# A change to a kernel

A Trainium2 kernel in raw Bass. Each change is traced through the code before it is run; then its result is given, and at the end why.

## The inputs

From the reference program:

~~~python
D_MODEL = 1024
BATCH = 1
SEQ = 512
DEPTH = 1
CTX_LEN = 256
GRID_W = 64
D_MIX = D_MODEL
RW_WIDTH = D_MIX // 2
RW_HEAD = 64
RW_HEADS = RW_WIDTH // RW_HEAD
DECAY_LORA = 64
AAA_LORA = 64
MLA_WIDTH = D_MIX - RW_WIDTH
MLA_HEADS = 8
QK_NOPE = 64
QK_ROPE = 32
QK_DIM = QK_NOPE + QK_ROPE
V_HEAD = MLA_WIDTH // MLA_HEADS
Q_LORA = 384
KV_LORA = 256
AXIS_DIM = QK_ROPE // 2
ROPE_THETA = 10000.0
Q_BLOCK = 128
NORM_EPS = 1e-6
LNX_EPS = 64e-5
ATTN_SCALE = QK_DIM ** -0.5
N_SHIFT = 3 * RW_WIDTH + 2 * DECAY_LORA + 2 * AAA_LORA
MLA_LAT = Q_LORA + KV_LORA + QK_ROPE
D_IN = N_SHIFT + RW_WIDTH + MLA_LAT + MLA_WIDTH
SPLITS = (N_SHIFT, N_SHIFT + RW_WIDTH, N_SHIFT + RW_WIDTH + MLA_LAT)
DEPTH_2 = 4
N_MIXERS = 3
HEAD_DIM = 64
MIX_WIDTH = D_MODEL
A_HEADS = 16
A_KV_HEADS = 4
A_GROUP = A_HEADS // A_KV_HEADS
A_IN = A_HEADS * HEAD_DIM + 2 * A_KV_HEADS * HEAD_DIM + MIX_WIDTH
B_HEADS = MIX_WIDTH // HEAD_DIM
WIN_H = 8
WIN_W = 16
C_HEADS = MIX_WIDTH // (2 * HEAD_DIM)
def setup_inputs(seed=0):
    out = dict(first_inputs(seed))
    for name, value in second_inputs(seed + 1).items():
        if name != "x":
            out[name + "_2"] = value
    return out
def setup_inputs(seed=0):
    import zlib
    import numpy as np
    out = dict(_drawn_inputs(seed))
    spreads = {}
    factors = {'ada_b': 3.98,
     'norm_g': 3.642,
     'rw_w2': 8.0,
     'rw_a0': 8.0,
     'rw_kk': 7.687,
     'rw_ka': 8.0,
     'rw_lnx_g': 8.0,
     'rw_lnx_b': 8.0,
     'mla_q_norm_g': 8.0,
     'mla_kv_norm_g': 8.0,
     'mla_w_uq': 4.961,
     'norm_g_2': 8.0,
     'ada_b_2': 7.901,
     'a_q_g_2': 8.0,
     'a_k_g_2': 8.0,
     'b_q_g_2': 8.0,
     'b_k_g_2': 8.0,
     'b_rpb_2': 8.0,
     'c_q_g_2': 8.0,
     'c_k_g_2': 8.0,
     'c_lam_q1_2': 64.0,
     'c_lam_k1_2': 64.0,
     'c_lam_q2_2': 7.788,
     'c_lam_k2_2': 22.007,
     'c_subln_g_2': 8.0}
    for name, (base, spread) in spreads.items():
        noise = np.random.default_rng([zlib.crc32(name.encode()), seed]).standard_normal(out[name].shape)
        drawn = base * np.exp(spread * noise) if base else spread * noise
        out[name] = jnp.asarray(drawn.astype(out[name].dtype))
    for name, factor in factors.items():
        out[name] = (out[name] * factor).astype(out[name].dtype)
    return out
~~~

## The kernel

This version passes the check below. Parts that the changes do not touch are left out, as marked.

~~~python
import math
from dataclasses import dataclass
from contextlib import ExitStack, contextmanager
import numpy as np
import concourse.bass as bass
from concourse import mybir
F32 = mybir.dt.float32
ALU = mybir.AluOpType
ACT = mybir.ActivationFunctionType
AX = mybir.AxisListType.X
P = 128
D = 1024
KT = D // P
SEQ, CTX = 512, 256
XT, CT = SEQ // P, CTX // P
NT = XT + CT
TOK = SEQ + CTX
GRID = 64
EPS = 1e-6
WCOLS = 512
# ... lines 21 to 46 left out
MASKS = ["up", "low", "up_i", "low_i"] + [f"up{m}" for m in LEVELS] + [f"low{m}" for m in LEVELS] + ["eye"]
# ... lines 48 to 96 left out
    def tick(self, n=1):
        self.count += n
        return self.sem, n
    def now(self):
        return self.sem, self.count
    def at(self, n):
        return self.sem, self.base + n
# ... lines 104 to 109 left out
        self.through = []
# ... lines 111 to 152 left out
    def counter(self, name):
        if name not in self.counters:
            self.counters[name] = Counter(self.stack.enter_context(self.nc.semaphore(name)))
        return self.counters[name]
    def bank(self, i, n=1):
        return self.psum[:, 512 * i:512 * (i + n)]
# ... lines 159 to 190 left out
def init_stage(pr):
# ... lines 192 to 197 left out
    with pr.stage() as (block, local):
        @block.sync
        def _(sync):
            sync.dma_start(pr.par[:, :], a["params"]).then_inc(*params_loaded.tick(16))
            sync.dma_start(pr.eye[:, :], a["eye"]).then_inc(*eye_loaded.tick(16))
# ... lines 203 to 233 left out
    last = {}
# ... lines 235 to 243 left out
        last[v] = done
# ... lines 245 to 251 left out
def mod_operands(pr, dve, silu_w, pick, block, step, chunks=1):
# ... lines 253 to 259 left out
    at = 2 * (chunks - 1 - c)
# ... lines 261 to 269 left out
        last = pe.matmul(ps[:, n * f:n * f + n], rows[:, P * f:P * f + P], pick[:, :], start=True, stop=True)
# ... lines 271 to 276 left out
def begin_stage(pr, out_t, bias_col, g_col):
    multiplied, copied, turned, operands = (pr.counter(s) for s in (
        "mod_multiplied", "mod_copied", "mod_turned", "mod_operands"))
    squared, rooted, scaled, flipped, moved_a, moved_v, chained, modulated = (pr.counter(n) for n in (
        "norm_squared", "norm_rooted", "norm_scaled", "norm_turned", "norm_moved_a", "norm_moved_v", "norm_chained",
        "norm_modulated"))
    with pr.stage() as (block, local):
# ... lines 284 to 293 left out
        def _(pe):
            def flip(i):
                pe.wait_ge(*scaled.at(i + 1))
# ... lines 297 to 335 left out
        def _(act):
# ... lines 337 to 345 left out
            def move(i):
                act.wait_ge(*flipped.at(i + 1))
                act.activation(out_t[:, 4:KT, P * i:P * i + P],
                               pr.bank(2 * (i % 2) + 1).rearrange("p (f t) -> p f t", f=4), ACT.Copy).then_inc(*moved_a.tick())
            def copy_rows(c):
# ... lines 351 to 353 left out
                act.activation(rows[:, c % 2, :], pr.bank(4 + c % 2), ACT.Copy).then_inc(*copied.tick())
# ... lines 355 to 383 left out
        def _(dve):
            def scale(i):
# ... lines 386 to 388 left out
                dve.tensor_scalar(xn[:, i % 2, :], pr.X[:, i, :], root[:, i:i + 1], None, ALU.mult).then_inc(*scaled.tick())
# ... lines 390 to 433 left out
def layer_in_stage(pr, layer, kind, ctx_out, q_t, k_t, v_s, z_s, follow=None):
# ... lines 435 to 442 left out
    units = []
# ... lines 444 to 468 left out
    with pr.stage() as (block, local):
# ... lines 470 to 473 left out
        at = 2 * WCOLS + (2 * NT * 64 if rope else 2 * 64)
# ... lines 475 to 605 left out
        def _(act):
            zs = 0
            def move(j):
# ... lines 609 to 620 left out
                act.activation(dst, src, ACT.Copy).then_inc(*moved.tick())
            def take_first(x):
# ... lines 623 to 625 left out
                act.activation(p1, part_of(2 * (plain + x), 0), ACT.Copy).then_inc(*p1_out.tick())
            def read_unit(i):
# ... lines 628 to 639 left out
                elif ck == "v":
                    act.activation(v_dst(t, part), ps(i), ACT.Copy).then_inc(*v_copied.tick())
                else:
                    if zs >= 2:
                        act.wait_ge(*z_gated.at(zs - 1))
                    act.activation(z_s[:, t, WCOLS * part:WCOLS * part + WCOLS], ps(i)[:, :], ACT.Copy, scale=0.5)
                    act.activation(tanh_z[:, zs % 2, :], ps(i)[:, :], ACT.Tanh, scale=0.5).then_inc(*z_read.tick())
# ... lines 647 to 674 left out
        def _(pool):
# ... lines 676 to 700 left out
            def cross_of(i):
# ... lines 702 to 705 left out
                pool.wait_ge(*tables.at(table_order.index(g) + 1))
# ... lines 707 to 761 left out
        def _(dve):
            steps = 0
            zs = 0
# ... lines 765 to 801 left out
            def gained(j):
# ... lines 803 to 810 left out
                dve.wait_ge(*tables.at(table_order.index(g) + 1))
# ... lines 812 to 840 left out
            def gate_of(i):
                nonlocal zs
                c, ck, part, t = units[i]
                dve.wait_ge(*z_read.at(zs + 1))
                zv = z_s[:, t, WCOLS * part:WCOLS * part + WCOLS]
                dve.scalar_tensor_tensor(zv, tanh_z[:, zs % 2, :], 1.0, zv, ALU.add, ALU.mult)\
                    .then_inc(*z_gated.tick())
                zs += 1
# ... lines 849 to 932 left out
def pair_units(pairs):
    units, groups = [], []
    for pair in pairs:
        tiles, group = pair["tiles"], len(groups)
        if pair["joined"]:
            for x in range(2):
                units.append(dict(group=group, at=2 * P * x, joined=True, rows=64, tiles=tiles[2 * x:2 * x + 2]))
        else:
            for x, tile in enumerate(tiles):
                units.append(dict(group=group, at=P * x, joined=False, **tile))
        groups.append(dict(dst=pair["dst"], last=len(units) - 1, z=[t["z"] for t in tiles]))
    return units, groups
def pair_attention(pr, local, pairs, next_mod, spare=None, entry=None):
    (scored, maxed, exped, filled, taken_a, taken_v, summed, scaled, mixed, finished, operands) = (
        pr.counter(s) for s in (
            "at_scored", "at_maxed", "at_exped", "at_turned", "at_moved_a", "at_moved_v", "at_chained", "at_weighted",
# ... lines 949 to 954 stand in the diff
    SIDE, OUT = pr.bank(6), pr.bank(7)
    rows_at = {(2 * c + 2 if n_pairs > 12 else c): c for c in range(6 if next_mod else 0)}
    columns_at = max(rows_at, default=-2) + 1
    gates_at = {g["last"] // 2: x for x, g in enumerate(groups)}
    if spare is None:
        prob = local("prob", [P, 2, 2, TOK])
        prob_t = entry.free[:, 0:24 * P].rearrange("p (x q) -> p x q", x=24)
    else:
        flat = pr.h_t[:, :, :].rearrange("p k t -> p (k t)")
        prob = flat[:, 0:4 * TOK].rearrange("p (u m k) -> p u m k", u=2, m=2)
        prob_t = spare[:, 0:24 * P].rearrange("p (x q) -> p x q", x=24)
    gate_t = local("gate_t", [P, SEQ])
# ... lines 967 to 971 left out
        silu_w, pick = local("silu_wide", [P, KT, 42]), local("pick_rows", [P, 12])
    def joined(i):
        return units[i]["joined"]
    def half_place(m):
        return pr.bank(3 * m, 3)
# ... lines 977 to 997 stand in the diff
            pe.wait_ge(*taken_v.at(steps_before(p) + e + 1))
        def score(i, m, a, b):
            unit = units[i]
            if joined(i):
                tile = unit["tiles"][a // CTX]
                return pe.matmul(score_at(i, m)[:, a:b], tile["q"][m], tile["k"][m], start=True, stop=True)
            return pe.matmul(score_at(i, m)[:, a:b], unit["q"][m], unit["k"][m][:, a:b], start=True, stop=True)
        def score_pair(p):
            c, d = 2 * p, 2 * p + 1
# ... lines 1007 to 1015 stand in the diff
                return
            if p:
# ... lines 1018 to 1047 stand in the diff
        def side_free(p):
            before = [c for at, c in rows_at.items() if at < p]
            if before:
                pe.wait_ge(*rows_taken.at(max(before) + 1))
            if 0 <= columns_at < p:
                pe.wait_ge(*columns_out.at(1))
        def turn_pair(p):
            a, b = 2 * p, 2 * p + 1
# ... lines 1056 to 1086 stand in the diff
                return
            kts = unit["keys"] // P
# ... lines 1089 to 1095 stand in the diff
            if done:
                pe.wait_ge(*gate_out.at(max(done) + 1))
        def sum_rows(p):
            w = pr.weights.get(pe)
            if rows_at[p] == 0:
                pe.wait_ge(*operands.at(2))
            side_free(p)
            wait_gates_out(p)
            mod_row_sums(pe, SIDE, silu_w, w, rows_at[p], 6).then_inc(*rows_done.tick())
# ... lines 1105 to 1112 left out
        if entry:
            entry.second_place(pe)
            pe.wait_ge(*exped.at(2))
            score_alone(1)
        for p in range(n_pairs):
# ... lines 1118 to 1123 left out
                sum_rows(p)
            do_mix(2 * p)
            do_mix(2 * p + 1)
            if p == columns_at:
                side_free(p)
                wait_gates_out(p)
# ... lines 1130 to 1136 stand in the diff
                for t in range(2):
                    cols, x = slice(CTX * t, CTX * t + CTX), 2 * m + t
                    last = act.activation(prob[:, i % 2, m, cols], score_at(i, m)[:, cols], ACT.Exp,
                                          bias=neg_max[:, i % 4, x:x + 1], accum_out=total[:, i % 4, x:x + 1])
                last.then_inc(*exped.tick())
                return
            keys = units[i]["keys"]
            act.activation(prob[:, i % 2, m, 0:keys], score_at(i, m), ACT.Exp, bias=neg_max[:, i % 4, m:m + 1],
                           accum_out=total[:, i % 4, m:m + 1]).then_inc(*exped.tick())
        def take_step(p, e):
            act.wait_ge(*filled.at(steps_before(p) + e + 1))
            if p:
                act.wait_ge(*mixed.at(2 * p))
            dst, src = step_out(0, e)
            act.activation(dst, src, ACT.Copy).then_inc(*taken_a.tick())
# ... lines 1152 to 1165 stand in the diff
                act.activation(pr.mod_sums[:, :, :].rearrange("p (c f) v -> p c f v", c=6),
                               SIDE[:, 0:48].rearrange("p (f c v) -> p c f v", c=6, v=2), ACT.Copy)\
                    .then_inc(*columns_out.tick())
            for e in range(steps(p)):
                take_step(p, e)
            if p in gates_at:
# ... lines 1172 to 1189 stand in the diff
            dve.wait_ge(*exped.at(2 * i + 2))
            if i >= 4:
                dve.wait_ge(*scaled.at(i - 3))
            sums = slice(0, 4 if joined(i) else 2)
            dve.reciprocal(inv[:, i % 4, sums], total[:, i % 4, sums]).then_inc(*summed.tick())
        def take_step(p, e):
            dve.wait_ge(*filled.at(steps_before(p) + e + 1))
            if p:
                dve.wait_ge(*mixed.at(2 * p))
            dst, src = step_out(1, e)
            dve.tensor_copy(dst, src).then_inc(*taken_v.tick())
        def finish(group):
            dve.wait_ge(*mixed.at(groups[group]["last"] + 1))
            dve.wait_ge(*gate_out.at(group + 1))
            dst = groups[group]["dst"]
            out, gate = OUT, gate_t[:, :]
            if units[groups[group]["last"]]["joined"]:
# ... lines 1207 to 1228 stand in the diff
                    beside_second()
                if next_mod:
                    mod_operands(pr, dve, silu_w, pick, 1, operands, 6)
                do_inverse(0)
                do_inverse(1)
            if p in rows_at:
                c = rows_at[p]
                dve.wait_ge(*rows_done.at(c + 1))
                mod_take(dve, mod_rows[:, :], SIDE, c, rows_taken.at(max(c, 1))).then_inc(*rows_taken.tick())
        finish(len(groups) - 1)
    def gpsimd(pool):
        if entry:
            entry.gates(pool)
        for i in range(n):
            pool.wait_ge(*summed.at(i + 1))
            if joined(i):
# ... lines 1245 to 1248 left out
                last.then_inc(*scaled.tick())
                continue
            z = units[i]["z"].rearrange("p (m f) -> p m f", m=2)
            pool.tensor_tensor(z, z, wide(inv[:, i % 4, 0:2], 2, 64), ALU.mult).then_inc(*scaled.tick())
# ... lines 1253 to 1282 left out
def window_pairs(q_t, k_t, v_s, v_mixed, z_s):
    pairs = []
    for j in range(8):
        rows = [slice(64 * m, 64 * m + 64) for m in range(2)]
        head = [slice(64 * (2 * j + m), 64 * (2 * j + m + 1)) for m in range(2)]
        tiles = [dict(window=None, keys=CTX, q=[q_t[s, j, P * t:P * t + P] for s in rows],
                      k=[[k_t[s, j, SEQ:TOK]] for s in rows],
                      v=[[v_s[:, x, h] for x in range(XT, NT)] for h in head],
                      z=z_s[:, t, P * j:P * j + P]) for t in range(XT, NT)]
        pairs.append(dict(pair=j, tiles=tiles, dst=q_t[:, j, SEQ:TOK], shape=lambda x: x))
    for j in range(8):
# ... lines 1294 to 1296 left out
        for t in range(XT):
# ... lines 1298 to 1305 left out
            ks = [near[m] + [k_t[rows[m], j, SEQ:TOK]] for m in range(2)]
            v_near, x = {0: (v_s, 0), 1: (v_mixed, 0), 2: (v_mixed, 1), 3: (v_s, 2)}[t]
            vs = [[v_near[:, x, h], v_near[:, x + 1, h], v_s[:, XT, h], v_s[:, XT + 1, h]] for h in head]
            tiles.append(dict(window=WINDOW_KIND[t], keys=2 * CTX, q=qs, k=ks, v=vs, z=z_s[:, t, P * j:P * j + P]))
# ... lines 1310 to 1313 left out
def window_attention(pr, local, entry, q_t, k_t, v_s, z_s):
    (scored, biased, maxed, exped, filled, emptied, summed, scaled, mixed, finished, operands) = (
        pr.counter(s) for s in (
            "at_scored", "at_weighted", "at_maxed", "at_exped", "at_turned", "at_moved_a", "at_chained", "at_combined",
            "at_mixed", "at_stored", "mod_operands"))
# ... lines 1319 to 1322 left out
    prob_t = scratch[:, 3 * D:5 * D].rearrange("p (u x q) -> p u x q", u=2, x=8)
    pairs = window_pairs(q_t, k_t, v_s, v_mixed, z_s)
    units, groups = [], []
    for pair in pairs:
        for col, tile in enumerate(pair["tiles"]):
            units.append(dict(group=len(groups), pair=pair["pair"], col=col, last=col == len(pair["tiles"]) - 1, **tile))
# ... lines 1329 to 1331 left out
    SPARE, OUT = pr.bank(6), pr.bank(7)
    steps = range(-3, n + 1)
    rows_at = {4 + 2 * c: c for c in range(6)}
    mod_cols_at = max(rows_at)
    def kts(i):
        return units[i]["keys"] // P
    def parts(i):
        return -(-2 * kts(i) // 4)
    fills = {}
    for i in steps:
        for g in range(parts(i) if 0 <= i < n else 0):
            fills["probs", i, g] = len(fills) + 1
        if 1 <= i and units[i - 1]["last"]:
            fills["gate", units[i - 1]["group"]] = len(fills) + 1
# ... lines 1346 to 1353 left out
        return emptied.at(max((x for x in spare_users if x < at), default=0))
    final_unit = {table_of(i): i for i in range(first_x, n)}
    prob, prob2 = local("prob", [P, 3, 2 * CTX]), entry.free[:, 0:4 * CTX].rearrange("p (u k) -> p u k", u=2)
    gate_t = entry.late[0][:, 0:SEQ]
# ... lines 1358 to 1366 left out
    def score(i, m):
        return pr.bank(2 * (i % 3) + m)[:, 0:units[i]["keys"]]
# ... lines 1369 to 1374 left out
    def tensor(pe, part):
        def do_score(i):
            if i >= 3:
                pe.wait_ge(*emptied.at(fills["probs", i - 3, parts(i - 3) - 1]))
            if i in rows_at:
# ... lines 1380 to 1384 left out
                pr.weights.release(scored.at(2 * i + 2))
            sizes = [CTX] if i < first_x else [P, P, CTX]
            for a, size in enumerate(sizes):
                at = sum(sizes[:a])
                for m in range(2):
                    last = pe.matmul(score(i, m)[:, at:at + size], units[i]["q"][m], units[i]["k"][m][a],
                                     start=True, stop=True)
                    if a == len(sizes) - 1:
                        last.then_inc(*scored.tick())
        def do_turn(i):
            pe.wait_ge(*exped.at(2 * i + 2))
            for g in range(parts(i)):
                for x in range(4):
                    kt, m = 2 * g + x // 2, x % 2
                    last = pe.transpose(turned(i, g)[:, P * x:P * x + P], prob_of(i, m)[:, P * kt:P * kt + P],
                                        pr.eye[:, :])
                last.then_inc(*filled.tick())
        def do_mix(i):
            group, col = units[i]["group"], units[i]["col"]
            if i == first_x:
                pe.wait_ge(*blended.at(6))
            if col == 0 and group:
                pe.wait_ge(*finished.at(group))
            for kt in range(kts(i)):
                if kt % 2 == 0:
                    pe.wait_ge(*emptied.at(fills["probs", i, kt // 2]))
                for m in range(2):
                    last = pe.matmul(OUT[64 * m:64 * m + 64, P * col:P * col + P], units[i]["v"][m][kt],
                                     prob_t[:, i % 2, 2 * kt + m, :], start=(kt == 0), stop=(kt == kts(i) - 1))
            last.then_inc(*mixed.tick())
        def do_gate(group):
            at = fills["gate", group]
            pe.wait_ge(*scaled.at(groups[group]["last"] + 1))
            pe.wait_ge(*before(at))
            for x, z in enumerate(groups[group]["z"]):
                last = pe.transpose(SPARE[:, P * x:P * x + P], z, pr.eye[:, :])
# ... lines 1421 to 1428 left out
        for i in range(n + 1):
# ... lines 1430 to 1433 left out
            if i >= 1:
                if units[i - 1]["last"]:
                    do_gate(units[i - 1]["group"])
                do_mix(i - 1)
            if i == mod_cols_at:
                pe.wait_ge(*maxed.at(2 * max(rows_at) + 2))
# ... lines 1440 to 1443 left out
    def scalar(act, part):
        def do_exp(i, m):
            act.wait_ge(*maxed.at(2 * i + m + 1))
            old = i - 2 if m else i - 3
            if old >= 0:
                act.wait_ge(*filled.at(fills["probs", old, parts(old) - 1]))
            act.activation(prob_of(i, m)[:, 0:units[i]["keys"]], score(i, m), ACT.Exp, bias=neg_max[:, i % 4, m:m + 1],
                           accum_out=total[:, i % 4, m:m + 1]).then_inc(*exped.tick())
        def take_turned(i, g):
# ... lines 1453 to 1455 left out
            act.activation(prob_t[:, i % 2, 4 * g:4 * g + 4, :], turned(i, g).rearrange("p (x q) -> p x q", q=P),
                           ACT.Copy).then_inc(*emptied.tick())
        def take_gate(group):
            act.wait_ge(*filled.at(fills["gate", group]))
            if group:
                act.wait_ge(*finished.at(group))
            width = P * len(groups[group]["z"])
            act.activation(gate_t[:, 0:width], SPARE[:, 0:width], ACT.Copy).then_inc(*emptied.tick())
        if part == "first":
            for i in range(2):
                do_exp(i, 0)
                do_exp(i, 1)
# ... lines 1468 to 1471 left out
        for i in range(n + 1):
# ... lines 1473 to 1475 left out
            if 1 <= i and units[i - 1]["last"]:
                take_gate(units[i - 1]["group"])
            if i == mod_cols_at:
                act.wait_ge(*filled.at(fills["mod_cols"]))
                act.activation(pr.mod_sums[:, :, :].rearrange("p (c f) v -> p c f v", c=6),
                               SPARE[:, 0:48].rearrange("p (f c v) -> p c f v", c=6, v=2), ACT.Copy)\
# ... lines 1482 to 1485 left out
    def vector(dve, part, beside_second=None):
        def do_max(i, m):
            dve.wait_ge(*scored.at(2 * i + m + 1))
            if i >= first_x:
                dve.wait_ge(*masked.at(2 * table_of(i) + m + 1))
                near = score(i, m)[:, 0:256]
                dve.tensor_tensor(near, near, table(table_of(i))[:, m, :], ALU.add).then_inc(*biased.tick())
                dve.wait_ge(*biased.at(biased_by(i) + m - 1))
            last = dve.tensor_reduce(neg_max[:, i % 4, m:m + 1], score(i, m), AX, ALU.max, negate=True)
            if i in rows_at:
                half = slice(256 * m, 256 * m + 256)
                last = mod_take(dve, mod_rows[:, half], beside(i, m), rows_at[i], maxed.at(2 * i - 2))
            last.then_inc(*maxed.tick())
        def do_inverse(i):
            dve.wait_ge(*exped.at(2 * i + 2))
            if i >= 4:
                dve.wait_ge(*scaled.at(i - 3))
            dve.reciprocal(inv[:, i % 4, :], total[:, i % 4, :]).then_inc(*summed.tick())
        def finish(group):
            dve.wait_ge(*mixed.at(groups[group]["last"] + 1))
            dve.wait_ge(*emptied.at(fills["gate", group]))
            width, shape = P * len(groups[group]["z"]), groups[group]["shape"]
            dve.tensor_tensor(groups[group]["dst"], shape(OUT[:, 0:width]), shape(gate_t[:, 0:width]), ALU.mult)\
                .then_inc(*finished.tick())
# ... lines 1510 to 1536 left out
    def gpsimd(pool):
# ... lines 1538 to 1553 left out
        def scale(i):
            pool.wait_ge(*summed.at(i + 1))
            z = units[i]["z"].rearrange("p (m f) -> p m f", m=2)
            pool.tensor_tensor(z, z, wide(inv[:, i % 4, :], 2, 64), ALU.mult).then_inc(*scaled.tick())
# ... lines 1558 to 1602 left out
def out_homes(local, tiles, z_s, k_t, v_s):
    def flat(x):
        return x[:, :, :].rearrange("p a b -> p (a b)")
    keys, values = flat(k_t), flat(v_s)
    wide_keys = k_t.shape[1] == KT
    size = KT // 2 * WCOLS // 2
# ... lines 1609 to 1617 left out
def out_sevens(pr, tiles, m_t, homes):
# ... lines 1619 to 1660 left out
    def seven_products(pe, c, p, w, beside=lambda at: None):
# ... lines 1662 to 1673 left out
        pe.wait_ge(*left_summed.at(4 * left_order.index(p) + 4))
# ... lines 1675 to 1686 left out
    def take_first(act, x):
# ... lines 1688 to 1690 left out
        act.activation(p1, part(unit(x) + 1, 0), ACT.Copy).then_inc(*p1_out.tick())
# ... lines 1692 to 1711 left out
def layer_out_stage(pr, m_t, z_s, k_t, v_s):
# ... lines 1713 to 1716 left out
    with pr.stage() as (block, local):
# ... lines 1718 to 1740 left out
        def _(act):
            act.wait_ge(*spread.at(1))
            act.activation(gate[:, :], pr.bank(0, 2), ACT.Copy).then_inc(*gates_copied.tick())
# ... lines 1744 to 1786 left out
def out_norm_stage(pr, tiles, m_t, bias_col, g_col, next_bank, columns=False, ctx_2=False):
    projected, gated, added = (pr.counter(s) for s in ("out_projected", "out_gated", "out_added"))
    spread, gates_copied = pr.counter("gate_spread"), pr.counter("gates_copied")
    (squared, rooted, scaled, flipped, normed_a, normed_v, chained, modulated) = (pr.counter(s) for s in (
        "norm_squared", "norm_rooted", "norm_scaled", "norm_turned", "norm_moved_a", "norm_moved_v", "norm_chained",
        "norm_modulated"))
# ... lines 1793 to 1800 left out
    with pr.stage() as (block, local):
# ... lines 1802 to 1804 left out
        ss, half, root = (local(x, [P, NT]) for x in ("sum_squares", "minus_half", "root"))
# ... lines 1806 to 1816 left out
        def _(pe):
            def flip(j):
                pe.wait_ge(*scaled.at(j + 1))
# ... lines 1820 to 1900 left out
        def _(dve):
            def scale(j):
# ... lines 1903 to 1905 left out
                dve.tensor_scalar(xn[:, j % 2, :], pr.X[:, order[j], :], root[:, j:j + 1], None, ALU.mult)\
                    .then_inc(*scaled.tick())
# ... lines 1908 to 1953 left out
        def _(pool):
# ... lines 1955 to 1959 left out
            def root_of(j):
# ... lines 1961 to 1963 left out
                pool.tensor_tensor(root[:, c], ss[:, c], half[:, c], ALU.pow).then_inc(*rooted.tick())
# ... lines 1965 to 1968 left out
            for c in range(2):
                for i, t in enumerate(tiles):
# ... lines 1971 to 1977 left out
                    if c == 1:
                        if ctx_2:
# ... lines 1980 to 1982 left out
                            pool.tensor_tensor(fn_root[:, f], fn_ss[:, f], half[:, f], ALU.pow).then_inc(*fn_rooted.tick())
# ... lines 1984 to 2011 left out
def late_turns(pr, tiles, o_s, z_s, m_t, head_norm, square):
    squared, summed, rooted, normed, gated, turned, moved = (pr.counter(s) for s in (
        "sub_squared", "sub_summed", "sub_rooted", "sub_chained", "late_gated", "late_turned", "late_moved"))
    gain, sums, keep, half, root = head_norm
# ... lines 2016 to 2043 left out
    def gpsimd(pool):
        pool.wait_ge(*summed.at(3))
        pool.tensor_tensor(root[:, slot, :], sums[:, slot, :], half[:, :], ALU.pow).then_inc(*rooted.tick())
# ... lines 2047 to 2053 left out
def out_seven_stage(pr, tiles, m_t, z_s, k_t, v_s, bias_col, g_col, next_bank, columns=False, turns=None):
    projected, gated, added = (pr.counter(s) for s in ("out_projected", "out_gated", "out_added"))
    spread, gates_copied = pr.counter("gate_spread"), pr.counter("gates_copied")
    (squared, rooted, scaled, flipped, normed_a, normed_v, chained, modulated) = (pr.counter(s) for s in (
        "norm_squared", "norm_rooted", "norm_scaled", "norm_turned", "norm_moved_a", "norm_moved_v", "norm_chained",
        "norm_modulated"))
# ... lines 2060 to 2065 left out
    with pr.stage() as (block, local):
# ... lines 2067 to 2069 left out
        ss, half, root = (local(x, [P, NT]) for x in ("sum_squares", "minus_half", "root"))
# ... lines 2071 to 2080 left out
        def _(pe):
            def flip(j):
                pe.wait_ge(*scaled.at(j + 1))
# ... lines 2084 to 2168 left out
        def _(dve):
# ... lines 2170 to 2177 left out
            def scale(j):
# ... lines 2179 to 2181 left out
                dve.tensor_scalar(xn[:, j % 2, :], pr.X[:, tiles[j], :], root[:, j:j + 1], None, ALU.mult)\
                    .then_inc(*scaled.tick())
# ... lines 2184 to 2238 left out
        def _(pool):
# ... lines 2240 to 2252 left out
            def root_of(j):
# ... lines 2254 to 2256 left out
                pool.tensor_tensor(root[:, c], ss[:, c], half[:, c], ALU.pow).then_inc(*rooted.tick())
# ... lines 2258 to 2312 left out
        at = 2 * NC * CH + NC * HEAD + XC * HEAD
# ... lines 2314 to 2337 left out
def shift_stage(pr, us, gate_s, masks, lora_w, ones, lnx, b):
# ... lines 2339 to 2365 left out
        at = P * ((2 * q + row) % 4)
# ... lines 2367 to 2390 left out
    with pr.stage() as (block, local):
# ... lines 2392 to 2433 left out
        def _(act):
            def gate(f):
# ... lines 2436 to 2440 left out
                act.activation(gate_s[:, g, :], gate_s[:, g, :], ACT.Copy, scale=0.5).then_inc(*tanhed.tick())
            act.wait_ge(*cleared.at(1))
            for r in range(2):
                act.wait_ge(*projected.at(r + 1))
                act.activation(padded[:, r, 1:1 + SEQ], x_ps(0, r), ACT.Copy).then_inc(*copied.tick())
# ... lines 2446 to 2632 left out
        at = 5 * big + small * i
        b[name] = work[:, at:at + small].rearrange("p (d c t) -> p d c t", d=2, c=XC)
    at = 0
# ... lines 2636 to 2645 left out
def rwkv_prepare_stage(pr, p, us, lora, ones, b, lnx, gate_s, mix_t, latent):
# ... lines 2647 to 2666 left out
    units = LATENTS[p]
# ... lines 2668 to 2671 left out
    finished = [x for x, u in enumerate(units)
# ... lines 2673 to 2686 left out
    def turn_bank(x):
        return pr.bank(3 if x % 2 else 2)
# ... lines 2689 to 2692 left out
    with pr.stage() as (block, local):
        norm = local("kk_norm", [P, 2 * NT])
        half = local("minus_half", [P, 2 * NT])
# ... lines 2696 to 2698 left out
        def _(act):
# ... lines 2700 to 2720 left out
            def take(x):
# ... lines 2722 to 2724 left out
                if kind == "z":
                    act.activation(latent["z" if p else "z_early"][t], ps, ACT.Copy, scale=0.5).then_inc(*z_read.tick())
# ... lines 2727 to 2743 left out
                act.activation(rows[:, x % 2, 0:w], ps[:, 0:w], ACT.Copy, scale=root[:, x % 2, :]).then_inc(*normed.tick())
# ... lines 2745 to 2755 left out
            if p == 0:
                act.activation(gate_rows[:, 0, :], pr.bank(7), ACT.Copy).then_inc(*mod_copied.tick())
            exponentials(0)
            if p == 0:
                act.wait_ge(*mod_multiplied.at(1))
                act.activation(gate_rows[:, 1, :], pr.bank(1), ACT.Copy).then_inc(*mod_copied.tick())
# ... lines 2762 to 2771 left out
        def _(pool):
            pool.memset(half[:, :], -0.5).then_inc(*pool_chained.tick())
            pool.wait_ge(*pool_chained.at(1))
            pool.wait_ge(*norms.at(2))
            pool.tensor_tensor(norm[:, :], norm[:, :], half[:, :], ALU.pow).then_inc(*rooted.tick())
            if p:
                pool.wait_ge(*y_squared.at(1))
                pool.tensor_tensor(stat[:, 3, :], stat[:, 1, :], half[:, 0:XC], ALU.pow).then_inc(*y_rooted.tick())
            for x in lat:
# ... lines 2781 to 2786 left out
                pool.tensor_tensor(root[:, x % 2, :], ss[:, x % 2, :], half[:, 0:1], ALU.pow).then_inc(*lat_rooted.tick())
# ... lines 2788 to 3005 left out
def blocks(x, m, odd):
    return x.rearrange("p c (b two m) -> p c b two m", two=2, m=m)[:, :, :, int(odd), :]
def rwkv_core_stage(pr, p, masks, b):
# ... lines 3009 to 3029 left out
    eye = masks[:, MASKS.index("eye"), :]
# ... lines 3031 to 3038 left out
    steps = [(li, m, bi) for li, m in enumerate(LEVELS[1:]) for bi in range(4)]
# ... lines 3040 to 3045 left out
    with pr.stage() as (block, local):
# ... lines 3047 to 3060 left out
        W, S, Y, U = 0, 2, 4, 6
        X, B = 6, 4
        @block.tensor
        def _(pe):
# ... lines 3065 to 3091 left out
            def finish(i):
# ... lines 3093 to 3099 left out
                products(B + i % 2, x_s, b["inv_t"], i, half=1 - d).then_inc(*p_done.tick())
# ... lines 3101 to 3193 left out
        def _(dve):
            for i in v_jobs:
# ... lines 3196 to 3200 left out
                if name == "nt":
# ... lines 3202 to 3206 left out
                    dve.wait_ge(*taken_v.at(v_jobs.index(i) + 1))
                    dve.tensor_tensor(t, src, wide(single(first, 1 - d), 1, len(chunks)), ALU.mult).then_inc(*begun.tick())
                    dve.wait_ge(*begun.now())
                    dve.tensor_tensor(t, t, wide(single(eye, 1 - d), 1, len(chunks)), ALU.add).then_inc(*begun.tick())
# ... lines 3211 to 3254 left out
        def _(act):
            for i in a_jobs:
                job = jobs[i]
                act.wait_ge(*multiplied.at(i + 1))
                act.activation(out(job), job_ps(i, job), ACT.Copy).then_inc(*taken_a.tick())
            for i, (li, m, bi) in enumerate(steps):
# ... lines 3261 to 3265 left out
                act.activation(x_s[:, d, a:e, :], step_ps(X + i % 2, e - a, CH), ACT.Copy).then_inc(*x_out.tick())
            for n in range(CC, NC):
                for d in range(2):
                    act.wait_ge(*y_done.at(nth(n - CC, d)))
                    act.activation(b["y"][:, d, orders[d][n], :], scan_ps(Y, d), ACT.Copy).then_inc(*y_out.tick())
        @block.gpsimd
        def _(pool):
            for d in range(2):
                t = b["inv_t"][:, d, :, :].rearrange("p c (s two) -> p c s two", two=2)[:, :, :, d]
                pool.tensor_copy(t, wide(single(eye, d), 1, NC)).then_inc(*identity.tick())
            for i in v_jobs:
                job = jobs[i]
                if job[0] == "nt":
                    name = ("up" if job[1] == 0 else "low") + str(LEVELS[1])
                    pool.wait_ge(*taken_v.at(v_jobs.index(i) + 1))
                    a, e = job[2][0], job[2][-1] + 1
                    pool.tensor_tensor(b["levels"][0][:, job[1], a:e, :], out(job),
                                       wide(masks[:, MASKS.index(name), :], 1, e - a), ALU.mult).then_inc(*levelled.tick())
# ... lines 3284 to 3320 left out
        pair_attention_stage(pr, pairs, next_mod=True, spare=kept)
def mla_heads_stage(pr, latent, q_t, k_t, v_s, mix_t, b, lnx, gate_s):
# ... lines 3323 to 3331 left out
    units = [("q", t) for t in range(XT)] + [("kv", t) for t in range(NT)]
    n = len(units)
    scale = QK ** -0.5
    with pr.stage() as (block, local):
# ... lines 3336 to 3361 left out
        def _(pe):
# ... lines 3363 to 3372 left out
            for i, (kind, t) in enumerate(units):
# ... lines 3374 to 3379 left out
                half = wn // 2
# ... lines 3381 to 3552 left out
def diff_units(q_t, k_t, v_s):
    units = []
    for queries in (range(XT, NT), range(XT)):
        keys = range(NT) if queries[0] < XT else range(XT, NT)
# ... lines 3557 to 3564 left out
def diff_attention(pr, local, entry, layer, units, o_s, z_s, m_t, head_norm):
    (scored, maxed, exped, filled, emptied, inverted, ratioed, combined, mixed, stored, operands) = (
        pr.counter(s) for s in (
            "at_scored", "at_maxed", "at_exped", "at_turned", "at_moved_a", "at_chained", "at_weighted", "at_combined",
            "at_mixed", "at_stored", "mod_operands"))
# ... lines 3570 to 3574 left out
    TURN, OUT = pr.bank(6), pr.bank(7)
    steps = range(-2, n + 1)
# ... lines 3577 to 3580 left out
    def kts(i):
# ... lines 3582 to 3598 left out
    prob_t = entry.rows[:, 0:2 * TOK].rearrange("p (u x q) -> p u x q", u=2, x=NT)
# ... lines 3600 to 3606 left out
    gain, sums, keep, half, root = head_norm
    first_places = {(1, 0): 1, (1, 1): 3, (2, 1): 5}
    def score(i, m, a=0, b=TOK):
        slot = (2 * i + m) % 3
        if (i, m) in first_places:
            return pr.bank(first_places[i, m])[:, a:b]
        return pr.bank(2 * slot, 2)[:, a:b]
# ... lines 3614 to 3623 left out
    def tensor(pe, part):
        def do_score(i):
            keys = units[i]["keys"]
# ... lines 3627 to 3699 left out
    def scalar(act, part):
        def do_exp(i, m):
            keys = units[i]["keys"]
            act.wait_ge(*maxed.at(2 * i + m + 1))
            if m == 0 and i >= 3:
                act.wait_ge(*filled.at(fills["probs", i - 3, parts(i - 3) - 1]))
            if m == 1 and i >= 2:
                act.wait_ge(*combined.at(i - 1))
            if i == 3 and m:
                entry.gates(act)
            dst = second_prob(i, keys) if m else prob[:, i % 3, 0:keys]
            act.activation(dst, score(i, m, 0, keys), ACT.Exp, bias=neg_max[:, i % 4, m:m + 1],
                           accum_out=total[:, i % 4, m:m + 1]).then_inc(*exped.tick())
# ... lines 3713 to 3751 left out
    def vector(dve, part, beside_second=None):
        def do_max(i, m):
            keys = units[i]["keys"]
            dve.wait_ge(*scored.at(2 * i + m + 1))
            dve.tensor_reduce(neg_max[:, i % 4, m:m + 1], score(i, m, 0, keys), AX, ALU.max, negate=True)\
                .then_inc(*maxed.tick())
# ... lines 3758 to 3762 left out
        def combine(i):
            keys = units[i]["keys"]
# ... lines 3765 to 3881 left out
    pr = Program(nc, args, out)
    a = args
    pr.X = pr.keep("x_tiles", [P, NT, D])
    pr.h_t = pr.keep("h_t", [P, KT, TOK])
    pr.par = pr.keep("params", [P, NPARAM])
    pr.eye = pr.keep("eye", [P, P])
    pr.silu_c = pr.keep("silu_c", [P, 32])
    pr.mu_self = pr.keep("mu_self", [P, SHIFT_TILES])
    pr.half_w0a0 = pr.keep("half_w0a0", [P, 16])
    pr.one_ka = pr.keep("one_ka", [P, 4])
    pr.ones = pr.keep("ones_column", [P, 2])
    pr.mod_sums = pr.keep("mod_sums", [P, 24, 2])
    pr.modulation = pr.keep("modulation", [P, 24, 2])
    pr.norm_scale = pr.keep("norm_scale", [P, 8, 2])
    pr.lam = pr.keep("lam", [P, 8])
    pr.rpb_pad = nc.dram_tensor("rpb_pad", [16 * 15 * P], F32)
    pr.x_aside = nc.dram_tensor("x_aside", [P, NT * D], F32)
    pr.rpb_wide = nc.dram_tensor("rpb_wide", [16 * 15 * QCOLS * SPAN], F32)
    pr.weights = Weights(pr)
# ... lines 3901 to 3945 left out
~~~

## The check

Each version is built for the chip and then run in the instruction-level simulator with its race detector on. The run must end, and the outputs must be finite and agree with the reference within bounds. A version can fail by a data race, a semaphore race, a deadlock, NaN or inf, wrong values, a read of memory that it has not written, or a refusal by the build. The simulator fills memory that was never written with NaN and refuses most reads of bytes that still belong to an earlier tile.

## Change 1, to the kernel above

~~~diff
--- before.py
+++ after.py
@@ -949,6 +949,7 @@
             "at_mixed", "at_stored", "mod_operands"))
     gate_out, columns_out = pr.counter("sub_gated"), pr.counter("mod_copied")
     rows_done, rows_taken, columns_done = pr.counter("mod_multiplied"), pr.counter("mod_taken"), pr.counter("mod_turned")
+    gates_turned = pr.counter("gates_turned")
     units, groups = pair_units(pairs)
     n, n_pairs = len(units), len(units) // 2
     by_rows = units[0]["rows"] == 64
@@ -977,21 +978,27 @@
     def score_at(i, m):
         if entry and i == 0 and m:
             return pr.bank(2, 2)[:, 0:TOK]
-        size = SEQ if joined(i) else TOK
-        return half_place(m)[:, size * (i % 2):size * (i % 2) + size]
+        if joined(i):
+            return half_place(m)[:, 2 * SEQ * (i % 2):][:, 0:SEQ]
+        return half_place(m)[:, TOK * (i % 2):TOK * (i % 2) + TOK]
     def blocks_of(i):
         if joined(i):
             return [(m, CTX * t + P * kt) for m in range(2) for kt in range(2) for t in range(2)]
-        return [(m, P * kt) for kt in range(units[i]["keys"] // P) for m in range(2)]
-    def turned_at(i, x):
-        return len(blocks_of(i)) * (i % 2) + x
+        kts = range(units[i]["keys"] // P)
+        if i % 2:
+            return [(m, P * kt) for m in (1, 0) for kt in kts]
+        return [(m, P * kt) for kt in kts for m in range(2)]
+    def turned_at(i, m, at):
+        return len(blocks_of(i)) * (i % 2) + blocks_of(i).index((m, at))
+    def turn_bank(half, e):
+        return pr.bank(((0, 5, 1), (3, 4, 2))[half][e])
     def steps(p):
         return 2 if joined(2 * p) else 3
     def steps_before(p):
         return sum(steps(x) for x in range(p))
     def step_out(half, e):
-        x = 8 * e + 4 * half
-        return prob_t[:, x:x + 4, :], half_place(half)[:, SEQ * e:SEQ * e + SEQ].rearrange("p (x q) -> p x q", q=P)
+        return (prob_t[:, 8 * e:8 * e + 8, 64 * half:64 * half + 64],
+                turn_bank(half, e).rearrange("p (x q) -> p x q", q=64))
     def tensor(pe, part):
         def wait_taken(p, e):
             pe.wait_ge(*taken_a.at(steps_before(p) + e + 1))
@@ -1007,9 +1014,9 @@
             if joined(c):
                 for i in (c, d):
                     if p:
-                        wait_taken(p - 1, i - c)
+                        wait_taken(p - 1, i - c if joined(2 * p - 1) else 2 * (i - c))
                     for a in range(0, SEQ, CTX):
-                        for m in range(2):
+                        for m in (1, 0):
                             last = score(i, m, a, a + CTX)
                             if a:
                                 last.then_inc(*scored.tick())
@@ -1018,30 +1025,37 @@
                 wait_taken(p - 1, 0)
             if by_rows:
                 for a in (0, 256):
-                    for m in range(2):
+                    for m in (1, 0):
                         score(c, m, a, a + 256)
-            else:
-                for m in range(2):
-                    score(c, m, 0, 512)
+                if p:
+                    wait_taken(p - 1, 1)
+                score(c, 1, 512, 768)
+                if p:
+                    wait_taken(p - 1, 2)
+                score(c, 0, 512, 768)
+                for m in (1, 0):
+                    score(d, m, 0, 256).then_inc(*scored.tick())
+                for a in (256, 512):
+                    for m in (1, 0):
+                        last = score(d, m, a, a + 256)
+                        if a == 512:
+                            last.then_inc(*scored.tick())
+                return
+            score(c, 1, 0, 512)
             if p:
                 wait_taken(p - 1, 1)
-            for m in range(2):
-                score(c, m, 512, 768)
-            for m in range(2):
-                score(d, m, 0, 256).then_inc(*scored.tick())
+            score(c, 1, 512, 768)
+            score(d, 1, 0, 256).then_inc(*scored.tick())
+            score(c, 0, 0, 512)
             if p:
                 wait_taken(p - 1, 2)
-            if by_rows:
-                for m in range(2):
-                    score(d, m, 256, 512)
-                for m in range(2):
-                    score(d, m, 512, 768).then_inc(*scored.tick())
-            else:
-                for m in range(2):
-                    score(d, m, 256, 768).then_inc(*scored.tick())
+            score(c, 0, 512, 768)
+            score(d, 0, 0, 256).then_inc(*scored.tick())
+            for m in (1, 0):
+                score(d, m, 256, 768).then_inc(*scored.tick())
         def score_alone(i):
             for a in (0, 256, 512):
-                for m in range(2):
+                for m in (1, 0):
                     last = score(i, m, a, a + 256)
                     if a == 512:
                         last.then_inc(*scored.tick())
@@ -1056,31 +1070,41 @@
             blocks = [prob[:, i % 2, m, at:at + P] for i in (a, b) for m, at in blocks_of(i)]
             zs = groups[gates_at[p]]["z"] if p in gates_at else []
             def wait_gates():
-                pe.wait_ge(*scaled.at(b + 1))
+                pe.wait_ge(*scaled.at(b))
                 if gates_at[p]:
-                    pe.wait_ge(*gate_out.at(gates_at[p]))
+                    pe.wait_ge(*finished.at(gates_at[p]))
                 side_free(p)
             pe.wait_ge(*exped.at(2 * a + 2))
-            for x, block in enumerate(blocks):
-                e, half, at = x // 8, x // 4 % 2, P * (x % 4)
+            low = [turn_bank(0, x // 8)[:, 64 * (x % 8):64 * (x % 8) + 64] for x in range(len(blocks))]
+            high = [turn_bank(1, x // 8)[:, 64 * (x % 8):64 * (x % 8) + 64] for x in range(len(blocks))]
+            low += [SIDE[:, 64 * x:64 * x + 64] for x in range(len(zs))]
+            high += [OUT[:, 256 + 64 * x:256 + 64 * x + 64] for x in range(len(zs))]
+            for x, block in enumerate(blocks + zs):
                 if x == 8:
+                    pe.wait_ge(*exped.at(2 * b + (2 if joined(b) else 1)))
+                if x == 16:
                     pe.wait_ge(*exped.at(2 * b + 2))
-                if x == len(blocks) - 8 and zs:
+                if x == len(blocks):
                     wait_gates()
-                    for y, z in enumerate(zs):
-                        pe.transpose(SIDE[:, P * y:P * y + P], z, pr.eye[:, :])
-                last = pe.transpose(half_place(half)[:, SEQ * e + at:SEQ * e + at + P], block, pr.eye[:, :])
-                if x % 8 == 7:
+                if zs and x == len(blocks) + len(zs) - 1:
+                    pe.wait_ge(*scaled.at(b + 1))
+                pe.transpose(low[x], block[0:64, :], pr.eye[0:64, 0:64])
+                last = pe.transpose(high[x], block[64:128, :], pr.eye[64:128, 64:128])
+                if x < len(blocks) and x % 8 == 7:
                     last.then_inc(*filled.tick())
+            if zs:
+                last.then_inc(*gates_turned.tick())
         def do_mix(i):
             unit = units[i]
             wait_taken(i // 2, steps(i // 2) - 1 if i % 2 else steps(i // 2) - 2)
             if unit["at"] == 0 and unit["group"]:
                 pe.wait_ge(*finished.at(unit["group"]))
+            if i % 2 == 0 and i // 2 in gates_at:
+                pe.wait_ge(*gate_out.at(gates_at[i // 2] + 1))
             if joined(i):
                 for kt in range(2):
                     for m in range(2):
-                        x = turned_at(i, 4 * m + 2 * kt)
+                        x = turned_at(i, m, P * kt)
                         last = pe.matmul(OUT[64 * m:64 * m + 64, unit["at"]:unit["at"] + CTX], unit["tiles"][0]["v"][m][kt],
                                          prob_t[:, x:x + 2, :].rearrange("p x q -> p (x q)"), start=(kt == 0), stop=(kt == 1))
                 last.then_inc(*mixed.tick())
@@ -1089,7 +1113,7 @@
             for kt in range(kts):
                 for m in range(2):
                     last = pe.matmul(OUT[64 * m:64 * m + 64, unit["at"]:unit["at"] + P], unit["v"][m][kt],
-                                     prob_t[:, turned_at(i, 2 * kt + m), :], start=(kt == 0), stop=(kt == kts - 1))
+                                     prob_t[:, turned_at(i, m, P * kt), :], start=(kt == 0), stop=(kt == kts - 1))
             last.then_inc(*mixed.tick())
         def wait_gates_out(p):
             done = [x for at, x in gates_at.items() if at <= p]
@@ -1130,7 +1154,7 @@
                 mod_columns(pe, SIDE[:, 0:48], mod_rows, pick).then_inc(*columns_done.tick())
     def scalar(act, part):
         def do_exp(i, m):
-            act.wait_ge(*maxed.at(2 * i + m + 1))
+            act.wait_ge(*maxed.at(2 * i + 2 - m))
             if i >= 2:
                 act.wait_ge(*filled.at(steps_before(i // 2 - 1) + steps(i // 2 - 1) - (0 if i % 2 else 1)))
             if joined(i):
@@ -1152,14 +1176,18 @@
         def take_gate(group):
             if group:
                 act.wait_ge(*finished.at(group))
-            act.activation(gate_t[:, :], SIDE, ACT.Copy).then_inc(*gate_out.tick())
+            act.wait_ge(*gates_turned.at(group + 1))
+            by_halves = gate_t[:, :].rearrange("p (x h q) -> p h x q", h=2, q=64)
+            act.activation(by_halves[:, 0, :, :], SIDE[:, 0:256].rearrange("p (x q) -> p x q", q=64), ACT.Copy)
+            act.activation(by_halves[:, 1, :, :], OUT[:, 256:512].rearrange("p (x q) -> p x q", q=64), ACT.Copy)\
+                .then_inc(*gate_out.tick())
         if part == "first":
+            do_exp(0, 1)
             do_exp(0, 0)
-            do_exp(0, 1)
         if part != "rest":
             return
+        do_exp(1, 1)
         do_exp(1, 0)
-        do_exp(1, 1)
         for p in range(n_pairs):
             if 0 <= columns_at == p - 1:
                 act.wait_ge(*columns_done.at(1))
@@ -1172,18 +1200,18 @@
                 take_gate(gates_at[p])
             if p + 1 < n_pairs:
                 for i in (2 * p + 2, 2 * p + 3):
-                    for m in range(2):
+                    for m in (1, 0):
                         do_exp(i, m)
     def vector(dve, part, beside_second=None):
         def do_max(i, m):
-            dve.wait_ge(*scored.at(2 * i + m + 1))
+            dve.wait_ge(*scored.at(2 * i + 2 - m))
             if joined(i):
                 dve.tensor_reduce(neg_max[:, i % 4, 2 * m:2 * m + 2],
                                   score_at(i, m).rearrange("p (t k) -> p t k", t=2), AX, ALU.max, negate=True)\
                     .then_inc(*maxed.tick())
                 return
             if i % 2:
-                dve.wait_ge(*exped.at(2 * i + m - 1))
+                dve.wait_ge(*exped.at(2 * i - m))
             dve.tensor_reduce(neg_max[:, i % 4, m:m + 1], score_at(i, m), AX, ALU.max, negate=True)\
                 .then_inc(*maxed.tick())
         def do_inverse(i):
@@ -1207,22 +1235,24 @@
                 out, gate = (x.rearrange("p (j q) -> p j q", j=2) for x in (out, gate))
             dve.tensor_tensor(dst, out, gate, ALU.mult).then_inc(*finished.tick())
         if part == "first":
+            do_max(0, 1)
             do_max(0, 0)
-            do_max(0, 1)
             return
+        do_max(1, 1)
         do_max(1, 0)
-        do_max(1, 1)
         for p in range(n_pairs):
             if p - 1 in gates_at:
                 finish(gates_at[p - 1])
             if p:
                 do_inverse(2 * p)
+            take_step(p, 0)
+            if p:
                 do_inverse(2 * p + 1)
-            for e in range(steps(p)):
+            for e in range(1, steps(p)):
                 take_step(p, e)
             if p + 1 < n_pairs:
                 for i in (2 * p + 2, 2 * p + 3):
-                    for m in range(2):
+                    for m in (1, 0):
                         do_max(i, m)
             if p == 0:
                 if beside_second:
~~~

### Trace

1. Hunks in order.
   - (a) A new counter `gates_turned`.
   - (b) `score_at` gives joined units banks 3m and 3m+2. `blocks_of` puts m=1 first for odd unjoined units. `turned_at(i, m, at)` is new. `turn_bank` names banks (0,5,1) low and (3,4,2) high. `step_out` moves 64 query columns of eight blocks.
   - (c) `score_pair` and `score_alone` put m=1 first and space the `wait_taken` calls differently.
   - (d) `turn_pair` splits each transpose into rows 0:64 and 64:128. Gates go to SIDE (bank 6) and OUT (bank 7) columns 256:512. The waits become `scaled.at(b)`, `finished.at(gates_at[p])` and a late `scaled.at(b + 1)`.
   - (e) `do_mix` waits for `gate_out` and uses the new index.
   - (f) `do_exp` and `do_max` are renumbered for m=1 first.
   - (g) `take_gate` waits for `gates_turned` and makes two copies into `gate_t`.
   - (h) On the vector queue, `take_step(p, 0)` moves ahead of `do_inverse(2 * p + 1)`.

2. Row tiles in one bank. A low transpose reads partitions 0:64 and a high one 64:128, so they sit in different row tiles. The Trainium skill's PSUM page says different row tiles may not write one bank at the same time. The pairs are 0/3, 5/4 and 1/2, and for gates 6/7. At x=7 to x=8 the high write is in bank 3 and the next low one in bank 5. No low and high transposes share a bank. The shapes fit: input [64,128], identity [64,64] from the diagonal of `eye`, output [128,64].

3. Unjoined pair, banks against scores. Unit a holds 0 and the first half of 1 (m=0), 3 and the first half of 4 (m=1). Unit b holds the rest of 1 and 2 (m=0), the rest of 4 and 5 (m=1).
   - Step 0 writes 0 and 3 after `exped.at(2 * a + 2)`.
   - Step 1 writes 5 and 4 after `exped.at(2b+1)`, which is unit b's m=1, since `do_exp` now runs m=1 first. Blocks 12 to 15 are unit b's m=1, kt 0 to 3, already exped.
   - Step 2 writes 1 and 2 after 2b+2.
   
   All three close.

4. Next scores. In the form that is not `by_rows`, bank 3 follows taken step 0, bank 4 (`score(c, 1, 512, 768)`) follows step 1, bank 0 follows step 0, and bank 1 follows step 2. Units d use 5 and 2 after step 2. The `by_rows` form waits for step 1 before bank 4 and step 2 before bank 1, with banks 5 and 2 later. The first `scored` tick comes after `score(d, 1, 0, 256)`, so nothing still writes bank 4 when the max of (c,1) starts. Closed.

5. Joined pair. Unit c is in banks 0/3, unit d in 2/5. Step 1 writes 5/4 after `exped.at(2b+2)`. After an unjoined pair, unit d waits for taken step `2 * (i - c)` = 2, which covers banks 5 and 2. After a joined pair it waits for step 1, which frees bank 5; bank 2 was freed by the exp. Closed.

6. Renumbered waits. `maxed.at(2i+2-m)` gives 1 for (0,1) and 2 for (0,0), the order of the vector engine's calls. For odd i, `exped.at(2 * i - m)` with i=1 gives 1 for m=1 and 2 for m=0: the exp of unit 0 on the shared bank is over. The `prob` reuse wait on `filled` still covers a's 12 blocks, because 16 are turned by step 1.

7. Index into `prob_t`. For unit b, m=0, kt=0 the index is 12+6=18, which is where block 18 was turned. A joined index is 4m+2kt and x:x+2 covers t=0,1. Each 128-column slot gets 0:64 from the scalar engine and 64:128 from the vector engine, and `wait_taken` waits for both. Closed.

8. Gate space in OUT. With four unjoined tiles, the last pair mixes into columns 256:512 and the gates are turned before that. Columns 0:256 hold finished products of the earlier pair. `do_mix(2p)` waits `gate_out.at(gates_at[i // 2] + 1)`, so the scalar engine has read bank 7. The earlier group's `finish` is covered by `finished.at(gates_at[p])`. `by_halves` puts h=0 at queries 0:64 of each tile. Closed.

9. Does each z reach its transpose after its scaling? The pool runs `for i in range(n)`, waits for `summed.at(i + 1)`, rewrites z in place for an unjoined unit, and ticks `scaled` once per unit. `scaled.at(b)` therefore means units up to a = b-1 are scaled. Unjoined, 4-tile group: z[0..3] belong to four units, the last one being b. z[0..2] need `scaled.at(b)` and z[3] needs `scaled.at(b + 1)`. The code gives exactly that.

10. The joined group. `pair_units` makes two units, with `tiles=tiles[2 * x:2 * x + 2]`, and `z=[t["z"] for t in tiles]` lists all four. So z[0], z[1] belong to unit a and z[2], z[3] to unit b. There are 16 blocks. At x=16 the wait is `scaled.at(b)`: unit a only. The wait `if zs and x == len(blocks) + len(zs) - 1` fires at x=19. The transposes at x=18 read z[2] with no wait for unit b. The removed code had `pe.wait_ge(*scaled.at(b + 1))` before any gate transpose. The joined scaling lines are left out, but `sums = slice(0, 4 ...)` and the tick per unit show unit b's four sums being applied under tick b+1.

11. Could something else order it? At x=18 the tensor engine has passed `exped.at(2b+2)`, `finished` of the previous group and `side_free`. The scaling of b needs `summed.at(b+1)` from `do_inverse(2 * p + 1)`, which the vector engine now issues after `take_step(p, 0)`. `finish` of the previous group comes earlier on that queue than this inverse, so its semaphore says nothing about it. None of these waits carries the pool's write. The read of z[2] and the pool's write are unordered.

12. Is the joined path reached? `score_pair` distinguishes `joined(2 * p - 1)` from an unjoined predecessor, and `finish` reshapes for joined groups. For a joined group `last` is the pair's odd unit, so every joined pair is in `gates_at`. The pair list itself is left out, but these branches point to joined pairs following unjoined ones.

13. Deadlock check. `finish` of the previous group waits only on mixes issued with the earlier pair. `do_inverse(2p+1)` needs step 0 filled, which precedes the gate transposes. `gates_turned` is ticked before the mixes wait for `gate_out`. The loop's `turn_pair` call is left out; nothing printed closes a cycle.

14. Weighing. Banks, indices and counts hold. The one fault is the z[2] transpose of a joined group, unordered with the pool's in-place multiply on any schedule. If the multiply lost the race, wrong values would follow, but the race detector should meet the pair of accesses first. The forecast is a data race in SBUF on `z`.

Verdict before the run: it fails with a data race (chance of passing: 7 in 100).

### Result

The version failed with a data race.

~~~text
RaceCondition: Single-core race (core 0)
READ(z_l0) without proper synchronization with prior op WRITE(z_l0) which is Pool instruction #416, but this READ is only synchronized with Pool instructions through #415.
Prior Instruction I-15491 :  PL TensorTensor wait:S[at_chained]>=50 out=[dt.float32@z_l0_set+4224:[[6144, 128], [1, 128]]] in=[dt.float32@z_l0_set+4224:[[6144, 128], [1, 128]], dt.float32@inv_total_14_set+4:[[16, 128], [2, 2], [0, 64]]] op=AluOpType.mult 
Current Instruction I-14312 :  PE Matmult out=[dt.float32@psum_set+3200:[[4096, 128], [1, 64]]] in=[dt.float32@eye_set:[[128, 64], [1, 64]], dt.float32@z_l0_set+4224:[[6144, 64], [1, 128]]] start_tensor_calc=True stop_tensor_calc=True is_transpose=True tile_size=(64, 128) tile_position=(0, 0) 
~~~

## Trying a fix

Step 10 found this fault. I-15491 waits `at_chained` >= 50, and its unit is a joined `b`. I-14312 writes psum 3200 = 6*512 + 128, `SIDE` column 128: `z[2]`, low half. The late `scaled.at(b + 1)` must precede `z[2]` there.

~~~diff
--- before.py
+++ after.py
@@ -1087,5 +1087,5 @@
                 if x == len(blocks):
                     wait_gates()
-                if zs and x == len(blocks) + len(zs) - 1:
+                if zs and x == len(blocks) + len(zs) - (2 if joined(b) else 1):
                     pe.wait_ge(*scaled.at(b + 1))
                 pe.transpose(low[x], block[0:64, :], pr.eye[0:64, 0:64])
~~~

With four z and a joined `b`, the wait now stands at x=18, before both halves of z[2], and covers z[3] too. Unjoined groups keep theirs. No deadlock follows: the inverse of `b` needs step 0, ticked long before, and the same wait already stood one transpose later. Joined pairs were the first to fail, so a fault later in them could still show; their banks, counts and `prob_t` slots recount cleanly, which makes a pass likely. Chance of passing: 88 in 100.

The patched version passed the check.

The passing run confirms step 10's fault and, in the simulator, the joined pairs' order; the patched version was not run on a chip. The patch cures the fault: joined groups give up z[2]'s overlap with unit `b`'s scaling, unjoined groups nothing. Raising `wait_gates` to `scaled.at(b + 1)` would also mend it, with more order than needed. The 50 in that wait does not by itself give the unit, since it includes `self.base`, whose setting is left out. The message still shows a `b`: the inverse operand starts at 4 in rows of 16, four per slot, so `i % 4` is 1 and the unit is odd whatever the base.

## Why change 1 failed

The rule comes from the kernel's own code: a tensor-queue read of `z` needs a wait that covers the Pool multiply which rewrites that tile in place, and a joined unit rewrites two tiles under one tick. Before the change, one wait for `scaled.at(b + 1)` stood ahead of every gate transpose and protected them all.

A chip could be harmed too: the Trainium skill's architecture page says engines run in parallel and unsynchronised access is a real hazard. The transpose could take unscaled z; not run.

The trace in hindsight. Step 10 decided it, with step 11 excluding other ordering. One false statement: step 13 says `finish` "waits only on mixes issued with the earlier pair"; it also has `dve.wait_ge(*gate_out.at(group + 1))`. That tick comes from the earlier pair's `take_gate`, so the step's conclusion is unharmed. Step 10 leaned on the left-out joined scaling lines, and step 12 inferred joined pairs from branches; the message's inverse operand, with its step of 2, bears both out. The patched version's pass settles, in the simulator only, the bank reuse, renumbered waits and deadlock doubts of steps 3 to 8 and 13. Step 2 rests on its bank numbers, since nothing printed shows that the check tests row tiles in one bank.

To carry over. When one wait before a group of reads is split and moved later, list for each read which producer's tick covers it, in every grouping the loop handles; here a joined unit owns two gate tiles and the late wait guarded only the last.
